# A change to a kernel

A Trainium2 kernel in raw Bass. Each change is traced through the code before it is run; then its result is given, and at the end why.

## The inputs

From the reference program:

~~~python
D_MODEL = 1024
BATCH = 1
SEQ = 512
DEPTH = 2
GRID_W = 64
CTX_LEN = 256
N_MIXERS = 2
BLK = 128
WINDOW = 128
ROPE_BASE = 10000.0
EPS = 1e-6
NEG_INF = -1e30
A_HEADS = 16
A_KV_HEADS = 4
A_GROUP = A_HEADS // A_KV_HEADS
A_HEAD_DIM = 64
A_WIDTH = A_HEADS * A_HEAD_DIM
A_KV_WIDTH = A_KV_HEADS * A_HEAD_DIM
A_IN = A_WIDTH + 2 * A_KV_WIDTH + A_WIDTH
B_HEADS = 16
B_NOPE = 64
B_ROPE = 32
B_V = 64
B_Q_RANK = 256
B_KV_RANK = 128
B_WIDTH = B_HEADS * B_V
B_IN = B_Q_RANK + B_KV_RANK + B_ROPE + B_WIDTH
CHUNK = 64
HEAD_DIM = 64
ROPE_THETA = 10000.0
A_Q_HEADS = (D_MODEL // 2) // HEAD_DIM
A_KV_HEADS_2 = A_Q_HEADS // 4
A_WINDOW = 128
A_PREV_CHUNKS = A_WINDOW // CHUNK
B_KEY_DIM = 128
B_VAL_DIM = 128
B_HEADS_2 = (D_MODEL // 2) // B_VAL_DIM
B_BLOCK = 32
C_HEADS = D_MODEL // HEAD_DIM
C_PREV_CHUNKS = 8
REL_CLIP = 128
D_FF = 2816
CONV_WIDTH = 3
A_Q_DIM = A_Q_HEADS * HEAD_DIM
A_KV_DIM = A_KV_HEADS_2 * HEAD_DIM
B_QK_DIM = B_HEADS_2 * B_KEY_DIM
ODD_IN = 3 * C_DIM
def setup_inputs(seed=0):
    out = dict(first_inputs(seed))
    for name, value in second_inputs(seed + 1).items():
        if name != "x":
            out[name + "_2"] = value
    return out
def setup_inputs(seed=0):
    import zlib
    import numpy as np
    out = dict(_drawn_inputs(seed))
    spreads = {}
    factors = {'norm_g_0': 4.621,
     'a_sinks_0': 8.0,
     'norm_g_1': 7.003,
     'b_q_norm_1': 8.0,
     'b_kv_norm_1': 4.59,
     'even_sinks_2': 8.0,
     'hgrn_norm_w_2': 3.477,
     'ffn_conv_b_2': 3.54}
    for name, (base, spread) in spreads.items():
        noise = np.random.default_rng([zlib.crc32(name.encode()), seed]).standard_normal(out[name].shape)
        drawn = base * np.exp(spread * noise) if base else spread * noise
        out[name] = __import__('jax').numpy.asarray(drawn.astype(out[name].dtype))
    for name, factor in factors.items():
        out[name] = (out[name] * factor).astype(out[name].dtype)
    return out
~~~

## The kernel

This version passes the check below. Parts that the changes do not touch are left out, as marked.

~~~python
from contextlib import ExitStack
import numpy as np
import concourse.bass as bass
from concourse import mybir
F32 = mybir.dt.float32
BF16 = mybir.dt.bfloat16
F32R = mybir.dt.float32r
U8 = mybir.dt.uint8
U32 = mybir.dt.uint32
ALU = mybir.AluOpType
ACT = mybir.ActivationFunctionType
AX_X = mybir.AxisListType.X
P = 128
D = 1024
KC = D // P
S = 512
C = 256
R = S + C
NT = S // P
# ... lines 20 to 41 left out
class Signal:
    def __init__(self, sem, name, values, final):
        self.sem, self.name, self.values, self.final, self.n = sem, name, values, final, 0
    def mark(self, *key):
        self.n += 1
        self.values[(self.name, key)] = self.n
        return self.sem, 1
    def __getitem__(self, key):
        key = key if isinstance(key, tuple) else (key,)
        if self.final:
            return self.sem, self.values[(self.name, key)]
        return self.sem, self.values.get((self.name, key), 1)
def build(nc, d, out, band_dram, values, final):
    ctx = ExitStack()
    with ctx:
        def sb(name, shape, dt=F32):
            return ctx.enter_context(nc.sbuf_tensor(name, shape, dt))
        def signal(name):
            return Signal(ctx.enter_context(nc.semaphore(name)), name, values, final)
        ps = ctx.enter_context(nc.psum_tensor("ps", [P, 8, 512], F32))
# ... lines 62 to 75 left out
        GB = over("GB", 0, 5120)
# ... lines 77 to 107 left out
        ctx.enter_context(nc.sbuf_tensor("regions", [P, max(overlays)], F32))
# ... lines 109 to 117 left out
        rotm = sb("rotm", [P, 2, P])
# ... lines 119 to 171 left out
        def rows(name, w, c0, n):
# ... lines 173 to 240 left out
        def ahead(act, key, more):
            upto = min(split_at[key] + more, len(split_keys) - 1)
            while split_done[0] <= upto:
                k = split_keys[split_done[0]]
                if split_done[0] >= SPLIT:
                    act.wait_ge(*grouped[values.get(("last use", split_keys[split_done[0] - SPLIT]), ())])
# ... lines 247 to 253 left out
        def claim(pe, b, *next_readers):
            for sgn, key in readers[b]:
                pe.wait_ge(*sgn[key])
            readers[b] = list(next_readers)
            return ps[:, b, :]
        def lin_bank(key):
            b = LIN[turn["lin"] % len(LIN)]
            turn["lin"] += 1
            values[("bank", key)] = b
            return b
# ... lines 264 to 268 left out
        def bank(key):
            return ps[:, values.get(("bank", key), 0), :]
# ... lines 271 to 281 left out
        def norm_square(act, st, k, src, rows):
            if k >= 2:
                act.wait_ge(*statted[st, k - 2])
            nc.scalar.activation(SQ[:, k % 2, 0:rows], src, ACT.Square).then_inc(*squared.mark(st, k))
# ... lines 286 to 303 left out
                nc.tensor.matmul(ps[:, values[("bank", "warm")], :], identb[:, :], maskb[:, :], start=True, stop=True)
# ... lines 305 to 314 left out
        def norm_spread(pe, st, nt, *next_readers):
            pe.wait_ge(*diag_made[st])
            for a, n in [(0, min(nt, 4))] + ([(4, nt - 4)] if nt > 4 else []):
                b = lin_bank(("rinv", st, a))
                claim(pe, b, *next_readers)
                for i in range(n):
                    ins = nc.tensor.matmul(ps[:, b, i * P:(i + 1) * P], STAT[:, 1, a + i:a + i + 1].to_broadcast([P, P]),
# ... lines 322 to 325 left out
        def score_span(A, r, i):
            tl = A["jobs"][r]["tiles"][i]
            n = 2 * (A["at"](r, i) % 2)
            return ps[:, n:n + 2, :].rearrange("p a b -> p (a b)")[:, tl["off"]:tl["off"] + tl["n"] * P]
        def att_scores(pe, A, r, i):
# ... lines 331 to 333 left out
            for b in (n, n + 1):
                claim(pe, b, (exp_made, (A["name"], r, i)))
# ... lines 336 to 341 left out
            for bk, ms in banks.items():
                for q, (c0, w, lhs, rhs) in enumerate(ms):
                    ins = nc.tensor.matmul(ps[:, bk, c0 % 512:c0 % 512 + w], lhs, rhs,
                                           start=(q == 0), stop=(q == len(ms) - 1), skip_group_check=True)
            ins.then_inc(*scores_made.mark(A["name"], r, i))
        def att_max(dve, A, r, i):
# ... lines 348 to 356 left out
            nc.vector.tensor_scalar(nb, MX[:, t % 4:t % 4 + 1], -A["scale"],
                                    NSINK[:, job["sink"]:job["sink"] + 1], ALU.mult, ALU.min)\
# ... lines 359 to 373 left out
        def att_rcp(dve, A, r):
# ... lines 375 to 377 left out
            if A["jobs"][r]["sink"] is not None:
                dve.wait_ge(*sink_made[A["name"], r])
                chain(dve, dve_step, nc.vector.tensor_tensor(SUM[:, a:a + 2, 0:nq], SUM[:, a:a + 2, 0:nq],
                                                             ESK[:, a:a + 2, 0:nq], ALU.add))
            nc.vector.reciprocal(RCP[:, a:a + 2, 0:nq], SUM[:, a:a + 2, 0:nq]).then_inc(*rcp_made.mark(A["name"], r))
        def att_spread(pe, A, r):
            key = ("bc", A["name"], r)
            b = t_bank(key)
            claim(pe, b, (bc_made, (A["name"], r)))
            pe.wait_ge(*rcp_made[A["name"], r])
            for i in range(A["jobs"][r]["nq"]):
                for h in (r - 1, r):
                    p0 = HD * (h % 2)
                    ins = nc.tensor.matmul(ps[p0:p0 + HD, b, i * P:(i + 1) * P],
# ... lines 392 to 394 left out
        def att_spread_keep(act, A, r):
# ... lines 396 to 399 left out
            nc.scalar.activation(A["bc"][:, 0:w], bank(("bc", A["name"], r))[:, 0:w], ACT.Copy)\
                .then_inc(*bc_made.mark(A["name"], r))
        def att_turn(pe, A, r, i):
            t = A["at"](r, i)
            pe.wait_ge(*exp_made[A["name"], r, i])
            for g, (first, blks, eng) in enumerate(A["jobs"][r]["tiles"][i]["lots"]):
                key = (A["name"], r, i, g)
                b = t_bank(("t",) + key)
                claim(pe, b, (pt_dve if eng == "dve" else pt_act, key))
                for q in range(len(blks)):
                    ins = nc.tensor.transpose(ps[:, b, q * P:(q + 1) * P],
                                              PB[:, t % 4, (first + q) * P:(first + q + 1) * P], ident[:, :])
                ins.then_inc(*turned.mark(*key))
        def att_keep(eng_name, A, r, i):
            for g, (first, blks, eng) in enumerate(A["jobs"][r]["tiles"][i]["lots"]):
# ... lines 415 to 423 left out
                src = bank(("t",) + key)[:, 0:len(blks) * P].rearrange("p (b q) -> p b q", q=P)
# ... lines 425 to 428 left out
        def att_pv(pe, A, r, q0, q1):
            n = len(A["jobs"][r]["pv"])
            if q0 == 0:
                claim(pe, 7, (o_made, (A["name"], A["jobs"][r]["pair"])))
# ... lines 433 to 436 left out
            for q in range(q0, q1):
                for h in (r - 1, r):
# ... lines 439 to 441 left out
                    ins = nc.tensor.matmul(ps[p0:p0 + HD, 7, a:z], v, PT[at][:, blk, q0_ + a:q0_ + z], start=(q == 0),
# ... lines 443 to 491 left out
        def att_pool(pool, A):
            for t in range(A["steps"]):
                if t in A["spread_at"]:
# ... lines 495 to 497 left out
                    nc.gpsimd.tensor_tensor(g, g, A["bc"][:, 0:g.shape[-1]], ALU.mult)\
# ... lines 499 to 570 left out
        def rope_products(dve, key, src, cos, sin, n, swap):
# ... lines 572 to 574 left out
            nc.vector.tensor_tensor(TMP[0:kp, 3, 0:n], src, cos, ALU.mult).then_inc(*dve_out.mark("cosed", *key))
            dve.wait_ge(*dve_out[("swapped",) + key])
            nc.vector.tensor_tensor(TMP[0:kp, 2, 0:n], TMP[0:kp, 2, 0:n], sin, ALU.mult)\
                .then_inc(*dve_out.mark("sinned", *key))
        def rope_sum(dve, key, dsts, n):
            dve.wait_ge(*dve_out[("sinned",) + key])
            for dst, p0, p1 in dsts:
                ins = nc.vector.tensor_tensor(dst, TMP[p0:p1, 2, 0:n], TMP[p0:p1, 3, 0:n], ALU.add)
# ... lines 583 to 607 left out
        e_i = part(15872, 2048).rearrange("p (t n) -> p t n", n=S)
# ... lines 609 to 623 left out
        def a_jobs():
            jobs = []
            for m in range(8):
                for seg in ("lat", "ctx"):
                    for hh in range(2):
# ... lines 629 to 632 left out
                        if seg == "lat":
                            for i in range(NT):
                                q = a_q2[m % 2][:, hh, i * P:(i + 1) * P]
                                lo, hi = max(i - 1, 0), min(i + 2, NT)
# ... lines 637 to 646 left out
                            pv += [(b, max(b - 1, 0) * P, min(b + 2, NT) * P, v(b)) for b in range(NT)]
# ... lines 648 to 661 left out
        def a_keep(dve, job, r):
# ... lines 663 to 666 left out
            chain(dve, dve_step, nc.vector.tensor_tensor(g, ps[:, 7, 0:nr], g, ALU.mult))
            two_parts(dve, a_oh[:, m, r0:r0 + nr], a_ol[:, m, r0:r0 + nr], g, ("A", (m, seg)))
        fill_at = {int(2.6 * f): f for f in range(len(fillers) + 1)}
        def a_fill_pe(pe, t):
# ... lines 671 to 673 left out
            if r and r % KC == 0:
                l, g, _ = fillers[r - KC]
                b = t_bank(("mods", l, g))
                claim(pe, b, (dve_out, ("mod", l, g)))
                pe.wait_ge(*dve_out["mrow", r - 1])
                for h in range(2):
                    ins = nc.tensor.matmul(ps[:, b, 8 * h:8 * h + 8], MROW[:, h * P:(h + 1) * P], sel8[:, :],
                                           start=True, stop=True)
                ins.then_inc(*grouped.mark("mods", l, g))
            if r < len(fillers):
                key = ("ada",) + fillers[r]
                b = t_bank(key)
                claim(pe, b, (dve_out, ("mrow", r)))
                landed_wait(pe, key)
                w, k = raw_slot(key), fillers[r][2]
                for j in range(4):
                    ins = nc.tensor.matmul(ps[32 * j:32 * j + 32, b, 0:256], SIL[:, k, :],
# ... lines 691 to 693 left out
        def a_fill_dve(dve, t):
# ... lines 695 to 697 left out
            if r and r % KC == 0:
                l, g, _ = fillers[r - KC]
                dve.wait_ge(*grouped["mods", l, g])
                src = bank(("mods", l, g))[:, 0:16].rearrange("p (h j s) -> p j h s", h=2, s=2)
                at = VCOL[f"ada_b_{l}"] + 8 * g
                for j in range(2):
                    ins = nc.vector.tensor_tensor(
                        MODS[:, l, 8 * g:8 * g + 8, j].rearrange("p (j h) -> p j h", h=2), src[:, :, :, j],
                        COL[:, at:at + 8].rearrange("p (j h) -> p j h", h=2), ALU.add)
                ins.then_inc(*dve_out.mark("mod", l, g))
            if r < len(fillers):
                key = ("ada",) + fillers[r]
                dve.wait_ge(*grouped[key])
                if fillers[r][2] == 0:
                    if r:
                        dve.wait_ge(*grouped["mods", *fillers[r - KC][:2]])
                    ins = nc.vector.tensor_copy(MROW[:, :], bank(key)[:, 0:256])
                else:
                    dve.wait_ge(*dve_out["mrow", r - 1])
                    ins = nc.vector.tensor_tensor(MROW[:, :], MROW[:, :], bank(key)[:, 0:256], ALU.add)
# ... lines 718 to 725 left out
        def b_jobs():
            jobs = []
            for m in range(16):
                p0 = HD * (m % 2)
                tiles = []
                for i in range(NT):
# ... lines 732 to 736 left out
                jobs.append({"nq": NT, "tiles": tiles, "pv": pv, "sink": None, "p0": p0, "pair": (m // 2, "lat")})
# ... lines 738 to 740 left out
        def b_keep(dve, job, r):
            g = b_gate(job)
            dve.wait_ge(*gated["B", r])
            nc.vector.tensor_tensor(g, ps[:, 7, :], g, ALU.mult).then_inc(*o_made.mark("B", job["pair"]))
        def b_prep_pe(pe, m, i):
            if i == 0:
                b = t_bank(("bq", m))
                claim(pe, b, (act_out, ("raw", "bq", m)))
                for k in range(2):
                    ins = nc.tensor.matmul(ps[0:96, b, :], b_uq[:, k, m * 96:(m + 1) * 96], b_cq[:, k, :],
                                           start=(k == 0), stop=(k == 1))
                ins.then_inc(*grouped.mark("bq", m))
            elif i < 3:
                a, n = ((0, S), (S, C))[i - 1]
                b = t_bank(("bk", m, a))
                claim(pe, b, (act_out, ("bk", m, a)))
                nc.tensor.matmul(ps[0:HD, b, 0:n], b_ukv[:, m * P:m * P + HD], b_ckv[:, a:a + n],
                                 start=True, stop=True).then_inc(*grouped.mark("bk", m, a))
        def b_prep_act(act, m, i):
            if i == 0:
# ... lines 761 to 763 left out
                nc.scalar.activation(b_raw[0:96, m % 2, :], bank(("bq", m))[0:96, :], ACT.Copy, scale=96 ** -0.5)\
                    .then_inc(*act_out.mark("raw", "bq", m))
            elif i < 3:
# ... lines 767 to 770 left out
                nc.scalar.activation(b_k[0:HD, m % 2, a:a + n], bank(("bk", m, a))[0:HD, 0:n], ACT.Copy)\
# ... lines 772 to 787 left out
        def e_jobs():
            jobs = []
            for m in range(4):
                for hh in range(2):
# ... lines 792 to 794 left out
                    for i in range(NT):
# ... lines 796 to 802 left out
                    for b in range(NT):
                        pv += [(b, b * P, (b + 1) * P, v(b))]
                        if b + 1 < NT:
                            pv += [(b, (b + 1) * P, (b + 2) * P, v(b))]
                    jobs.append({"nq": NT, "tiles": tiles, "pv": pv, "sink": 16 + 2 * m + hh, "p0": p0,
                                 "pair": (m, "lat")})
            return jobs
        def scaled_parts(dve, name, job, r, hi, lo):
            dve.wait_ge(*bc_made[name, r])
            chain(dve, dve_step, nc.vector.tensor_tensor(OT, ps[:, 7, :], BC, ALU.mult))
# ... lines 813 to 818 left out
        def o_jobs():
            jobs = []
            for m in range(16):
                p0 = HD * (m % 2)
                tiles = []
                for i in range(NT):
# ... lines 825 to 828 left out
                pv = [(b, b * P, S, o_v[:, b, m * HD:(m + 1) * HD]) for b in range(NT)]
                jobs.append({"nq": NT, "tiles": tiles, "pv": pv, "sink": None, "p0": p0, "pair": (m // 2, "lat")})
# ... lines 831 to 859 left out
        def o_wait(pe, r, i):
            if i == 0:
                pe.wait_ge(*pool_out["band low", r])
# ... lines 863 to 870 left out
        def sync_program(sp):
# ... lines 872 to 874 left out
            sp.wait_ge(consts_in, 16 * values.get("nconst", 1))
            for k in range(8):
                sp.dma_start(ada0(k), d["ada_w_0"][k * P:(k + 1) * P, 0:2 * D]).then_inc(ada_in[k // 2], 16)
            for n, (key, src, kc, w, _) in enumerate(panels):
                if n >= RAW:
# ... lines 880 to 882 left out
                    else:
                        sp.wait_ge(*grouped[values.get(("last use", last[0]), ())])
# ... lines 885 to 887 left out
            for t in range(NT):
                sp.dma_start(out[0, t * P:(t + 1) * P, :], OUTB[:, t * D:(t + 1) * D]).then_inc(stored, 16)
            sp.wait_ge(stored, 16 * NT)
        def gpsimd_program(pool):
# ... lines 892 to 901 left out
            nc.gpsimd.tensor_copy(ext[:, 0:384], ext[:, 384:385].to_broadcast([16, 384]))\
                .then_inc(*pool_out.mark("ext"))
            pool.wait_ge(*pool_out["ext"])
# ... lines 905 to 907 left out
            att_pool(pool, ATT_A)
            pool.wait_ge(*dve_out["roped", "aq", 7])
            pool.dma_start(ROPE[:, :, :], d["k_rope_b"]).then_inc(rope_in[1], 16)
            split_low(pool, ("a_o", 7))
            pool.wait_ge(*x_made["ao", 7, "ctx"])
            pool.dma_start(b_ukv, d["b_w_ukv_1"]).then_inc(heads_in, 16)
            pool.dma_start(b_uq, d["b_w_uq_1"].rearrange("(k p) n -> p k n", p=P)).then_inc(heads_in, 16)
            split_low(pool, ("b_g", 7))
            att_pool(pool, ATT_B)
            pool.wait_ge(*dve_out["roped", "bq", 15])
# ... lines 918 to 924 stand in the diff
            pool.wait_ge(*split_lo[("o_q", 7),])
            for m in range(16):
                if m >= 2:
                    pool.wait_ge(*scores_made["O", m - 2, 3])
                pool.dma_start(o_band[:, m % 2, :], band_row(m)).then_inc(band_in[m % 2], 16)
                pool.wait_ge(band_in[m % 2], 16 * (m // 2 + 1))
                nc.gpsimd.memset(o_band[64:P, m % 2, 448:512], NEG).then_inc(*pool_out.mark("band", m))
                pool.wait_ge(*pool_out["band", m])
                nc.gpsimd.tensor_copy(o_bh[:, m % 2, :], o_band[:, m % 2, :]).then_inc(*pool_out.mark("band high", m))
                pool.wait_ge(*pool_out["band high", m])
                nc.gpsimd.tensor_tensor(o_bl[:, m % 2, :], o_band[:, m % 2, :], o_bh[:, m % 2, :].bitcast(F32),
                                        ALU.subtract).then_inc(*pool_out.mark("band low", m))
                pool.wait_ge(*pool_out["band low", m])
# ... lines 938 to 949 left out
        def tensor_program(pe):
            pe.wait_ge(consts_in, 16 * values.get("nconst", 1))
            pe.wait_ge(*const_made["o3"])
            pe.wait_ge(*dve_out["vr_zero"])
            claim(pe, 7, (dve_out, ("cols",)))
            for t, vs in enumerate(VEC_TILES):
                k = sum(n for _, n in vs)
                ins = nc.tensor.transpose(ps[:, 7, t * P:t * P + k], VR[0:k, t, :], ident[0:k, 0:k])
            ins.then_inc(*vec_turned.mark(0))
            pe.wait_ge(rows_in, 16 * 6)
            for t in range(6):
                for hf in range(2):
                    b = lin_bank(("xt", t, hf))
                    claim(pe, b, (act_out if hf else dve_out, ("xt", t, hf)))
                    for c in range(4):
                        ins = nc.tensor.transpose(ps[:, b, c * P:(c + 1) * P],
# ... lines 966 to 969 left out
            claim(pe, lin_bank("ada0"), (act_out, ("mrow0",)))
            for k in range(8):
                if k % 2 == 0:
                    pe.wait_ge(ada_in[k // 2], 32)
                for g in range(4):
                    ins = nc.tensor.matmul(ps[32 * g:32 * g + 32, values[("bank", "ada0")], :], SIL[:, k, :],
# ... lines 976 to 981 left out
            claim(pe, 7, (dve_out, ("modcols",)))
            pe.wait_ge(*act_out["mrow0"])
            for c in range(4):
                ins = nc.tensor.matmul(ps[:, 7, 8 * c:8 * c + 8], mrow0[:, c * P:(c + 1) * P], sel8[:, :],
# ... lines 986 to 1003 left out
            for t in range(NT):
                for hf in range(2):
                    b = lin_bank(("out", t, hf))
                    claim(pe, b, (act_out if hf else dve_out, ("out", t)))
                    for c in range(4):
                        ins = nc.tensor.transpose(ps[:, b, c * P:(c + 1) * P],
# ... lines 1010 to 1018 left out
        def lin(pe, stage, key, m, h_, segs, *reader_of, ready=None, split=True):
# ... lines 1020 to 1025 left out
            for name, r0, nr in segs:
                gk = (stage, m, name)
                b = lin_bank(gk)
                claim(pe, b, *[f(m, name) for f in reader_of])
                if ready:
                    for k in range(8):
                        pe.wait_ge(*ready(k))
                        if split:
                            ins = split_product(ps[:, b, 0:nr], lambda k: (wh[:, k, :], wl[:, k, :]), h_(r0, nr), [k],
                                                k == 0, k == 7)
                        else:
                            ins = nc.tensor.matmul(ps[:, b, 0:nr], w[:, k, :], h_(r0, nr)(k), start=(k == 0), stop=(k == 7))
                elif split:
                    ins = split_product(ps[:, b, 0:nr], lambda k: (wh[:, k, :], wl[:, k, :]), h_(r0, nr), range(8))
                else:
                    for k in range(8):
                        ins = nc.tensor.matmul(ps[:, b, 0:nr], w[:, k, :], h_(r0, nr)(k), start=(k == 0), stop=(k == 7))
# ... lines 1043 to 1045 left out
        def lin_pair(pe, two, h_, segs, ready):
            outs = []
            for stage, key, m, reader_of in two:
                pe.wait_ge(*split_lo[key,])
                for name, r0, nr in segs:
                    b = lin_bank((stage, m, name))
                    claim(pe, b, reader_of(m, name))
                    outs.append((stage, key, m, name, r0, nr, b))
            for k in range(8):
                pe.wait_ge(*ready(k))
                for stage, key, m, name, r0, nr, b in outs:
                    wh, wl = parts_of(key)
                    ins = split_product(ps[:, b, 0:nr], lambda k: (wh[:, k, :], wl[:, k, :]), h_(r0, nr), [k],
# ... lines 1059 to 1063 left out
        def lin_rows(pe, stage, name, c, nn, tiles, reader):
            for t in tiles:
                claim(pe, lin_bank((stage, t)), reader(t))
            for hf in range(2):
# ... lines 1068 to 1070 left out
                for t in tiles:
                    b = values[("bank", (stage, t))]
                    hs = h_at(t * P, P)
                    ins = split_product(ps[:, b, 0:nn], lambda k: hs(4 * hf + k), lambda k: (wh[:, k, :], wl[:, k, :]),
# ... lines 1075 to 1100 left out
        def mixer_b_pe(pe):
# ... lines 1102 to 1118 left out
            for t in range(6):
                for hf in range(2):
                    b = lin_bank(("bv", t, hf))
                    claim(pe, b, (act_out if hf else dve_out, ("bv", t, hf)))
                    nc.tensor.matmul(ps[:, b, :], b_ckv[:, t * P:(t + 1) * P], wkv[:, hf * 8:hf * 8 + 8, HD:P],
# ... lines 1124 to 1138 left out
        def even_pe(pe):
# ... lines 1140 to 1149 left out
            for i in range(2):
                lin_rows(pe, f"ei{i}", "e_i", i, 256, range(4), lambda t: (act_out, (f"ei{i}", t)))
# ... lines 1152 to 1167 left out
        g_vb = GB[:, 0:1024].rearrange("p (b n) -> p b n", n=512)
        g_ke = GB[:, 1024:1536].rearrange("p (t n) -> p t n", n=P)
# ... lines 1170 to 1173 left out
        def hgrn_pe(pe):
            for n in range(4):
                b = lin_bank(("ket", n))
                claim(pe, b, (act_out, ("ket", n)))
                pe.wait_ge(*dve_out["ke", n])
                for t in range(NT):
                    ins = nc.tensor.transpose(ps[:, b, t * P:(t + 1) * P], e_f[:, n, t * P:(t + 1) * P], ident[:, :])
                ins.then_inc(*grouped.mark("ket", n))
                b = lin_bank(("gs", n))
                claim(pe, b, (dve_out, ("gs", n)))
                pe.wait_ge(*dve_out["kd", n])
                pe.wait_ge(*dve_out["qd", n])
                for t in range(NT):
                    ins = nc.tensor.matmul(ps[:, b, t * P:(t + 1) * P], e_kd[:, n, t * P:(t + 1) * P],
# ... lines 1188 to 1199 stand in the diff
                        norm_spread(pe, f"g{n - 1}", 4, (dve_out, ("hg_n", n - 1)))
                claim(pe, 7, (dve_out, ("go", n)))
                pe.wait_ge(*dve_out["gs", n])
                for t in range(NT):
                    nc.tensor.matmul(ps[:, 7, t * P:(t + 1) * P], e_i[:, t, n * P:(n + 1) * P], g_s[:, t, :],
                                     start=(t == 0), stop=False, skip_group_check=True)
                for t in range(NT):
                    pe.wait_ge(*dve_out["st", n, t])
                    for b4 in range(4):
                        b = 4 * t + b4
                        ins = nc.tensor.matmul(ps[:, 7, b * 32:(b + 1) * 32], g_st[:, b, :],
# ... lines 1211 to 1215 left out
        def ffn_pe(pe, l):
            before, after = ("s02", "s03") if l == 0 else ("s12", "s13")
            for what, i in ffn_order():
# ... lines 1219 to 1228 left out
                for m in range(8):
# ... lines 1230 to 1232 left out
                    b = lin_bank(gk)
                    claim(pe, b, (dve_out, ("part", l, i, m)))
                    for k in range(n):
# ... lines 1236 to 1238 left out
                        ins = split_product(ps[:, b, :], lambda k: (wh[:, k, :], wl[:, k, :]),
# ... lines 1240 to 1258 left out
        def copy_out(act, dst, key, done, func=ACT.Copy, scale=1.0, src=None):
            act.wait_ge(*grouped[key])
            nc.scalar.activation(dst, src if src is not None else bank(key)[:, 0:dst.shape[-1]], func, scale=scale)\
                .then_inc(*act_out.mark(*done))
        def scalar_program(act):
# ... lines 1264 to 1274 left out
            load(rotm[:, :, :], d["k_rot"])
# ... lines 1276 to 1281 left out
            values["nconst"] = nconst[0]
# ... lines 1283 to 1288 left out
            for t in range(6):
                act.wait_ge(*x_turned[t, 1])
                nc.scalar.activation(XC[:, 4:8, t * P:(t + 1) * P],
                                     bank(("xt", t, 1)).rearrange("p (c q) -> p c q", q=P), ACT.Copy)\
# ... lines 1293 to 1297 left out
            nc.scalar.activation(mrow0, bank("ada0"), ACT.Copy).then_inc(*act_out.mark("mrow0"))
# ... lines 1299 to 1302 left out
            for m in range(2):
                copy_out(act, raw[m % 2], ("ak", m, "lat"), ("raw", "ak", m))
                act.wait_ge(*grouped["ak", m, "ctx"])
                src = bank(("ak", m, "ctx"))
# ... lines 1307 to 1341 left out
            nc.scalar.activation(raw[0][96:P, :], bank(("kr", 0, "lat"))[96:P, :], ACT.Copy)\
                .then_inc(*act_out.mark("kr", "lat"))
            act.wait_ge(*grouped["kr", 0, "ctx"])
            for j in range(2):
                ins = nc.scalar.activation(b_k[64:96, j, S:R], bank(("kr", 0, "ctx"))[96:P, 0:C], ACT.Copy)
# ... lines 1347 to 1391 left out
            for i in range(2):
                ahead(act, ("e_i", i, 0), 2)
                for t in range(4):
                    copy_out(act, e_i[:, t, i * 256:(i + 1) * 256], (f"ei{i}", t), (f"ei{i}", t))
                ahead(act, ("e_i", i, 1), 3)
# ... lines 1397 to 1426 left out
            for t in range(NT):
                act.wait_ge(*x_turned["out", t, 1])
                nc.scalar.activation(OUTB[:, t * D + 512:(t + 1) * D], bank(("out", t, 1)), ACT.Copy)\
# ... lines 1430 to 1441 left out
        def high_parts(act, st, shift=None, l=None):
# ... lines 1443 to 1450 left out
        def hgrn_act_gates(act):
            for n in range(4):
                act.wait_ge(*dve_out["f", n])
                nc.scalar.activation(e_f[:, n, :], e_f[:, n, :], ACT.Ln).then_inc(*act_out.mark("lf", n))
            for n in range(4):
                act.wait_ge(*dve_out["lc", n])
                nc.scalar.activation(e_qb[:, n, :], e_cum[:, n, :], ACT.Exp).then_inc(*act_out.mark("ec", n))
                nc.scalar.activation(e_kd[:, n, :], e_cum[:, n, :], ACT.Exp, scale=-1.0).then_inc(*act_out.mark("enc", n))
                nc.scalar.activation(e_f[:, n, :], e_f[:, n, :], ACT.Exp).then_inc(*act_out.mark("elc", n))
        def hgrn_act(act):
# ... lines 1461 to 1467 stand in the diff
                    hgrn_square(act, n - 1)
            hgrn_square(act, 3)
        def hgrn_square(act, n):
            norm_act(act, f"g{n}", 1, lambda k: g_o, lambda k: dve_out["go", n], S)
            norm_sqrt(act, f"g{n}", 1, 4)
        def ffn_act(act, l):
            after = "s03" if l == 0 else "s13"
            ahead(act, ("up_u", l, 0), 2)
            def gelu(m):
# ... lines 1477 to 1485 left out
            for what, i in ffn_order():
                if what == "up":
# ... lines 1488 to 1490 left out
                    nc.scalar.activation(f_u[:, i % 2, :], bank((f"u{l}", i, "lat")), ACT.Copy)\
# ... lines 1492 to 1502 left out
        def vector_program(dve):
# ... lines 1504 to 1507 left out
            for t, vs in enumerate(VEC_TILES):
                k = sum(n for _, n in vs)
                ins = nc.vector.tensor_copy(COL[:, t * P:t * P + k], ps[:, 7, t * P:t * P + k])
            ins.then_inc(*dve_out.mark("cols"))
            dve.wait_ge(*dve_out["cols"])
            dve.wait_ge(consts_in, 16 * values.get("nconst", 1))
            nc.vector.tensor_copy(identb[:, :], ident[:, :])
            nc.vector.tensor_copy(flip[:, :], rotm[:, 1, :]).then_inc(*dve_out.mark("flip"))
            nc.vector.tensor_copy(maskb[:, :], maskf).then_inc(*dve_out.mark("masks"))
            nc.vector.tensor_copy(hmask[:, :], HM[:, :]).then_inc(*dve_out.mark("hmask"))
            nc.vector.tensor_scalar(NSINK[:, :], SINK[:, :], -1.0, None, ALU.mult).then_inc(*dve_out.mark("nsink"))
# ... lines 1519 to 1523 left out
            for t in range(6):
                dve.wait_ge(*x_turned[t, 0])
                nc.vector.tensor_copy(XC[:, 0:4, t * P:(t + 1) * P],
                                      bank(("xt", t, 0)).rearrange("p (c q) -> p c q", q=P))\
# ... lines 1528 to 1530 left out
            src = ps[:, 7, 0:32].rearrange("p (c g j) -> p g c j", g=4, j=2)
            for j in range(2):
                ins = nc.vector.tensor_tensor(
                    MODS[:, 0, 0:16, j].rearrange("p (g c) -> p g c", c=4), src[:, :, :, j],
                    COL[:, VCOL["ada_b_0"]:VCOL["ada_b_0"] + 16].rearrange("p (g c) -> p g c", c=4), ALU.add)
# ... lines 1536 to 1554 left out
            nc.vector.tensor_tensor(TMP[96:P, 2, :], TMP[96:P, 2, :], ROPE[96:P, 1, :], ALU.mult)
            chain(dve, dve_step, nc.vector.tensor_tensor(TMP[96:P, 3, :], raw[0][96:P, :], ROPE[96:P, 0, :], ALU.mult))
            for j in range(2):
                ins = nc.vector.tensor_tensor(b_k[64:96, j, 0:S], TMP[96:P, 2, :], TMP[96:P, 3, :], ALU.add)
            ins.then_inc(*dve_out.mark("krs"))
            norm_recip(dve, "nkv", 6)
            for a, n in ((0, S), (S, C)):
                dve.wait_ge(*rinv_made["nkv", a // P])
                ins = nc.vector.scalar_tensor_tensor(b_ckv[:, a:a + n], b_ckv[:, a:a + n], col("b_kv_norm_1", 0),
                                                     bank(("rinv", "nkv", a // P))[:, 0:n], ALU.mult, ALU.mult)
# ... lines 1565 to 1568 left out
            for k in range(2):
                nc.vector.scalar_tensor_tensor(b_cq[:, k, :], b_cq[:, k, :], col("b_q_norm_1", k),
                                               bank(("rinv", "nq", 0)), ALU.mult, ALU.mult)\
                    .then_inc(*dve_out.mark("cqn", k))
            for t in range(6):
                dve.wait_ge(*grouped["bv", t, 0])
                nc.vector.tensor_copy(b_v[:, t, 0:512], bank(("bv", t, 0))).then_inc(*dve_out.mark("bv", t, 0))
# ... lines 1576 to 1581 left out
            for k in range(8):
                nc.vector.scalar_tensor_tensor(XC[:, k, 0:S], XC[:, k, 0:S], col("final_g", k),
                                               bank(("rinv", "nf", 0)), ALU.mult, ALU.mult)\
# ... lines 1585 to 1592 left out
            for i in range(4):
                for t in range(4):
                    dve.wait_ge(*grouped[f"ov{i}", t])
                    nc.vector.tensor_copy(o_v[:, t, i * 256:(i + 1) * 256], bank((f"ov{i}", t))[:, 0:256])\
# ... lines 1597 to 1605 left out
            for t in range(NT):
                dve.wait_ge(*x_turned["out", t, 0])
                nc.vector.tensor_copy(OUTB[:, t * D:t * D + 512], bank(("out", t, 0))).then_inc(*dve_out.mark("out", t))
        def residual(dve, st, segs, l):
            for m in range(8):
                for j, (s, r0, nr) in enumerate(segs):
                    dve.wait_ge(*grouped[st, m, s])
                    nc.vector.scalar_tensor_tensor(XC[:, m, r0:r0 + nr], bank((st, m, s))[:, 0:nr],
                                                   MODS[:, l, 16 + m, j:j + 1], XC[:, m, r0:r0 + nr], ALU.mult, ALU.add)\
                        .then_inc(*(x_made.mark(st, m, s) if len(segs) == 2 else x_made.mark(st, m)))
        def gains(dve, l):
            chain(dve, dve_step, nc.vector.tensor_scalar(GS[:, :, :], MODS[:, l, 8:16, :], 1.0, None, ALU.add))
            for j in range(2):
                ins = nc.vector.tensor_tensor(GS[:, :, j], GS[:, :, j],
                                              COL[:, VCOL[f"norm_g_{l}"]:VCOL[f"norm_g_{l}"] + 8], ALU.mult)
            ins.then_inc(*dve_out.mark("modb", l))
            dve.wait_ge(*dve_out["modb", l])
        def normed_parts(dve, st, l=None, w=None):
            dve.wait_ge(*rinv_made[st, 0 if l is None else 4])
            segs = LAT if l is None else BOTH
            for k in range(9):
                if k < 8:
                    if k >= 2:
                        dve.wait_ge(*h_made[st, k - 2])
                    for j, (s, r0, nr) in enumerate(segs):
                        gain = col("norm_w_2", 8 * w + k) if l is None else GS[:, k, j:j + 1]
                        ins = nc.vector.scalar_tensor_tensor(SQ[:, k % 2, r0:r0 + nr], XC[:, k, r0:r0 + nr], gain,
                                                             bank(("rinv", st, 4 * j))[:, 0:nr], ALU.mult, ALU.mult)
                    ins.then_inc(*dve_out.mark("scaled", st, k))
                if k >= 1:
                    q = k - 1
                    dve.wait_ge(*act_out["hh", st, q])
                    for j, (s, r0, nr) in enumerate(segs):
# ... lines 1639 to 1641 left out
                        else:
                            ins = nc.vector.scalar_tensor_tensor(lo, t, MODS[:, l, q, j:j + 1], hi.bitcast(F32),
                                                                 ALU.add, ALU.subtract)
                    ins.then_inc(*h_made.mark(st, q))
        def keep_y(dve, st, key):
            for m in range(8):
                dve.wait_ge(*grouped[key(m)])
                nc.vector.tensor_copy(y_of[st][:, m, :], bank(key(m))).then_inc(*dve_out.mark("y", st, m))
        def add_y(dve, st, w):
            dve.wait_ge(*rinv_made[st, 0])
            for k in range(9):
                if k < 8:
                    nc.vector.scalar_tensor_tensor(y_of[st][:, k, :], y_of[st][:, k, :], col("norm_w_2", 8 * w + k),
                                                   bank(("rinv", st, 0)), ALU.mult, ALU.mult)\
                        .then_inc(*dve_out.mark("ynormed", st, k))
                if k >= 1:
                    dve.wait_ge(*dve_out["ynormed", st, k - 1])
                    nc.vector.tensor_tensor(XC[:, k - 1, 0:S], XC[:, k - 1, 0:S], y_of[st][:, k - 1, :], ALU.add)\
# ... lines 1660 to 1665 left out
        def even_dve(dve):
# ... lines 1667 to 1672 left out
            chain(dve, dve_step, nc.vector.tensor_tensor(LB[:, 0, :], LB[:, 1, :], LB[:, 2, :], ALU.add))
            chain(dve, dve_step, nc.vector.reciprocal(LB[:, 3, :], LB[:, 0, :]))
            chain(dve, dve_step, nc.vector.tensor_tensor(LB[:, 4, :], LB[:, 1, :], LB[:, 3, :], ALU.mult))
            chain(dve, dve_step, nc.vector.tensor_scalar(LB[:, 5, :], LB[:, 4, :], -1.0, 1.0, ALU.mult, ALU.add))
            for n in range(4):
                dve.wait_ge(*act_out["ef", n])
                nc.vector.tensor_scalar(e_f[:, n, :], e_f[:, n, :], LB[:, 5, n:n + 1], LB[:, 4, n:n + 1],
                                        ALU.mult, ALU.add).then_inc(*dve_out.mark("f0", n))
                dve.wait_ge(*dve_out["f0", n])
                nc.vector.tensor_scalar(e_kk[:, n, :], e_f[:, n, :], -1.0, 1.0, ALU.mult, ALU.add)\
                    .then_inc(*dve_out.mark("f", n))
            for n in range(4):
                dve.wait_ge(*act_out["lf", n])
                nc.vector.tensor_tensor_scan(e_cum[:, n, :], scan_mask[:, :], e_f[:, n, :], 0.0, ALU.mult, ALU.add)\
# ... lines 1687 to 1692 left out
            for n in range(4):
# ... lines 1694 to 1697 left out
                nc.vector.tensor_tensor(e_qb[:, n, :], bank(("eqb", n, "lat")), e_qb[:, n, :], ALU.mult)\
                    .then_inc(*dve_out.mark("qd", n))
                dve.wait_ge(*act_out["elc", n])
                nc.vector.tensor_tensor(e_kd[:, n, :], e_kd[:, n, :], e_kk[:, n, :], ALU.mult)\
                    .then_inc(*dve_out.mark("kd", n))
                nc.vector.tensor_tensor(e_f[:, n, :], e_f[:, n, :], e_kk[:, n, :], ALU.mult)\
# ... lines 1704 to 1708 left out
        def hgrn_dve(dve):
# ... lines 1710 to 1712 left out
            for n in range(4):
                for t in range(NT):
                    if t == 0:
# ... lines 1716 to 1718 left out
                        for tt in range(NT):
                            ins = nc.vector.copy_predicated(g_s[:, tt, :], hmask[:, :],
                                                            bank(("gs", n))[:, tt * P:(tt + 1) * P])
                        ins.then_inc(*dve_out.mark("gs", n))
                        chain(dve, dve_step, nc.vector.memset(g_st[:, 0, :], 0.0))
                    if t >= 1:
                        states(dve, n, t - 1)
                    if n and t == 1:
                        norm_recip(dve, f"g{n - 1}", 4)
                    if n and t == 2:
                        hgrn_gated(dve, n - 1)
                states(dve, n, 3)
                dve.wait_ge(*grouped["go", n])
# ... lines 1732 to 1747 stand in the diff
                                           ALU.mult, ALU.mult).then_inc(*dve_out.mark("hg_n", n))
            dve.wait_ge(*dve_out["hg_n", n])
# ... lines 1750 to 1756 stand in the diff
                    ins.then_inc(*dve_out.mark("st", n, t))
# ... lines 1758 to 1764 stand in the diff
                elif b != 14:
                    chain(dve, dve_step, ins)
        def ffn_dve(dve, l):
            cw, cb = f"conv_w{l}", "ffn_conv_b_2"
            y = y_of["s03" if l == 0 else "s13"]
            def conv(m):
                u, c = f_u[:, m % 2, :], f_c[:, m % 2, :]
                dve.wait_ge(*act_out["u", l, m])
                if m >= 2:
                    dve.wait_ge(*act_out["gelu", l, m - 2])
                chain(dve, dve_step, nc.vector.tensor_scalar(c, u, col(cw, 44 + m), col(cb, 22 * l + m),
                                                             ALU.mult, ALU.add))
                chain(dve, dve_step, nc.vector.scalar_tensor_tensor(c[:, 1:S], u[:, 0:S - 1], col(cw, 22 + m),
                                                                    c[:, 1:S], ALU.mult, ALU.add))
                nc.vector.scalar_tensor_tensor(c[:, 2:S], u[:, 0:S - 2], col(cw, m), c[:, 2:S],
                                               ALU.mult, ALU.add).then_inc(*dve_out.mark("conv", l, m))
            def gate(m):
                dve.wait_ge(*act_out["gelu", l, m])
                dve.wait_ge(*grouped[f"v{l}", m, "lat"])
                nc.vector.tensor_tensor(f_e[:, m % 2, :], bank((f"v{l}", m, "lat")), f_e[:, m % 2, :],
                                        ALU.mult).then_inc(*dve_out.mark("prod", l, m))
# ... lines 1786 to 1789 left out
            for what, i in ffn_order():
# ... lines 1791 to 1795 left out
                for m in range(8):
                    dve.wait_ge(*grouped[f"down{l}", i, m])
                    src = bank((f"down{l}", i, m))
                    if i == 0:
                        ins = nc.vector.tensor_copy(y[:, m, :], src)
                    else:
                        dve.wait_ge(*dve_out["part", l, i - 1, m])
                        ins = nc.vector.tensor_tensor(y[:, m, :], src, y[:, m, :], ALU.add)
# ... lines 1804 to 1882 left out
def program(nc, arrays, values, final):
# ... lines 1884 to 1886 left out
    build(nc, d, out, band, values, final)
def kernel(**inputs):
# ... lines 1889 to 1891 left out
    values = {}
    for final in (False, True):
        nc = bacc.Bacc("TRN2", target_bir_lowering=False, num_devices=1)
        program(nc, arrays, values, final)
    r = run(nc, [{f"in_{n}": v for n, v in arrays.items()}], core_ids=[0])
    return r.results[0]["out_0"]
~~~

## The check

Each version is built for the chip and then run in the instruction-level simulator with its race detector on. The run must end, and the outputs must be finite and agree with the reference within bounds. A version can fail by a data race, a semaphore race, a deadlock, NaN or inf, wrong values, a read of memory that it has not written, or a refusal by the build. The simulator fills memory that was never written with NaN and refuses most reads of bytes that still belong to an earlier tile.

## Change 1, to the kernel above

~~~diff
--- before.py
+++ after.py
@@ -918,7 +918,6 @@
             pool.dma_start(ROPE[:, :, :], d["k_rope_e"]).then_inc(rope_in[2], 16)
             split_low(pool, ("e_gb", 3))
             pool.wait_ge(*o_made["E", (3, "lat")])
-            hgrn_values(pool)
             split_low(pool, ("down", 0, 2, 7))
             pool.wait_ge(ext_in, 32)
             split_low(pool, ("o_q", 7))
@@ -1188,12 +1187,19 @@
                                            e_qb[:, n, t * P:(t + 1) * P], start=True, stop=True)
                 ins.then_inc(*grouped.mark("gs", n))
                 pe.wait_ge(*act_out["ket", n])
+                if n == 0:
+                    for i in range(2):
+                        pe.wait_ge(*act_out[f"ei{i}", 3])
+                for q in range(4):
+                    claim(pe, lin_bank(("gd", n, q)), (dve_out, ("st", n, 3)))
                 for t in range(NT):
-                    b = lin_bank(("gd", n, t))
-                    claim(pe, b, (dve_out, ("st", n, t)))
-                    pe.wait_ge(*pool_out["vb", n, t])
-                    nc.tensor.matmul(ps[:, b, :], g_ke[:, t, :], g_vb[:, t % 2, :], start=True, stop=True)\
-                        .then_inc(*grouped.mark("gd", n, t))
+                    for q in range(4):
+                        rows = slice(32 * q, 32 * q + 32)
+                        ins = nc.tensor.matmul(ps[:, values[("bank", ("gd", n, q))], t * P:(t + 1) * P], g_ke[rows, t, :],
+                                               e_i[rows, t, n * P:(n + 1) * P], start=True, stop=True,
+                                               tile_position=(32 * q, 0))
+                ins.then_inc(*grouped.mark("gd", n))
+                for t in range(NT):
                     if n and t == 1:
                         norm_stats(pe, f"g{n - 1}", 1, 4, 2)
                     if n and t == 2:
@@ -1461,7 +1467,7 @@
             for n in range(4):
                 act.wait_ge(*grouped["ket", n])
                 if n >= 1:
-                    act.wait_ge(*grouped["gd", n - 1, 3])
+                    act.wait_ge(*grouped["gd", n - 1])
                 nc.scalar.activation(g_ke[:, :, :], bank(("ket", n)).rearrange("p (t n) -> p t n", n=P), ACT.Copy)\
                     .then_inc(*act_out.mark("ket", n))
                 if n:
@@ -1732,16 +1738,6 @@
                 nc.vector.tensor_copy(g_o, ps[:, 7, :]).then_inc(*dve_out.mark("go", n))
             norm_recip(dve, "g3", 4)
             hgrn_gated(dve, 3)
-        def hgrn_values(pool):
-            for n in range(4):
-                for t in range(NT):
-                    pool.wait_ge(*act_out[f"ei{n // 2}", t])
-                    if n or t >= 2:
-                        pool.wait_ge(*(grouped["gd", n, t - 2] if t >= 2 else grouped["gd", n - 1, t + 2]))
-                    for b in range(4):
-                        ins = nc.gpsimd.tensor_scalar(g_vb[:, t % 2, b * P:(b + 1) * P], e_i[:, t, n * P:(n + 1) * P],
-                                                      rotm[:, 0, b:b + 1], None, ALU.mult)
-                    ins.then_inc(*pool_out.mark("vb", n, t))
         def hgrn_gated(dve, n):
             dve.wait_ge(*rinv_made[f"g{n}", 0])
             nc.vector.scalar_tensor_tensor(g_rec, g_o, col("hgrn_norm_w_2", n), bank(("rinv", f"g{n}", 0)),
@@ -1750,7 +1746,7 @@
             chain(dve, dve_step, nc.vector.tensor_tensor(g_rec, g_rec, e_gb[:, n, :], ALU.mult))
             two_parts(dve, e_oh[1][:, n, :], e_ol[1][:, n, :], g_rec, ("hg", n))
         def states(dve, n, t):
-            dve.wait_ge(*grouped["gd", n, t])
+            dve.wait_ge(*grouped["gd", n])
             for b4 in range(4):
                 b = 4 * t + b4
                 if b == 15:
@@ -1758,7 +1754,7 @@
                     dve.wait_ge(*dve_out["st", n, t])
                     return
                 ins = nc.vector.scalar_tensor_tensor(g_st[:, b + 1, :], g_st[:, b, :], blk_decay[:, n, b:b + 1],
-                                                     bank(("gd", n, t))[:, b4 * P:(b4 + 1) * P], ALU.mult, ALU.add)
+                                                     bank(("gd", n, b4))[:, t * P:(t + 1) * P], ALU.mult, ALU.add)
                 if b4 == 3:
                     ins.then_inc(*dve_out.mark("st", n, t))
                     dve.wait_ge(*dve_out["st", n, t])
~~~

### Trace

**Step 1. The hunks.**
- Pool program: `hgrn_values(pool)` goes; `split_low` up to `("down", 0, 2, 7)` follows the `o_made["E", (3, "lat")]` wait directly.
- `hgrn_pe`: waits on `ei0`/`ei1` at n=0; four `lin_bank` claims under `("gd", n, q)`; sixteen K=32 matmuls reading `g_ke[rows]` and `e_i[rows]`; one mark `("gd", n)`. The `vb` wait goes.
- `hgrn_act`: its `g_ke` reuse wait becomes `grouped["gd", n - 1]`.
- `hgrn_values` is deleted, with the writes to `g_vb` and the marks `vb`.
- `states`: the wait becomes `grouped["gd", n]`, and the operand is bank `("gd", n, b4)`, columns of `t`.

**Step 2. Are the products the same?**
Before, bank `("gd", n, t)` held, in columns `b*P:(b+1)*P`, `g_ke[:, t, :]` transposed times `e_i[:, t, n*P:(n+1)*P]` scaled by `rotm[:, 0, b:b+1]`. The contents of `k_rot` are not printed. `GRID`-independent constants give `B_BLOCK = 32`, and `states` indexes decays by `b = 4 * t + b4`, sixteen blocks over 512 rows, so a column that selects rows 32b to 32b+31 fits. Now bank q, columns `t*P`, holds the product over rows 32q..32q+31 of tile t.
First trip: b=0 reads bank `("gd", n, 0)` columns 0:128. Middle trip: t=1, b4=2, b=6 reads bank q=2 columns 128:256, rows 64..95 of tile 1. Last: t=3, b4=2, b=14 reads bank q=2 columns 384:512; b=15 returns. The transposed indexing matches on both sides, provided the unseen mask is the plain 0/1 block selector.

**Step 3. Are the operands legal?**
`g_ke[rows, t, :]` is 32 by 128 and `e_i[rows, t, ...]` is 32 by 128, both starting at 32q. The output is 128 partitions by 128 columns. Row position 32q equals the operands' start partition, and the output starts at partition 0, so column position 0. The Trainium skill's tensor-engine page asks exactly for this match at 0/32/64/96. `e_i` was already a matmul operand in the `go` product with `g_s`, and `g_ke` was already the stationary operand. Their common dtype is suggested by `regions` being F32; the definition of `part` is left out.

**Step 4. Does the local name `rows` break a call?**
`rows` is also a function in `build`. The assignment makes it local to `hgrn_pe` only. No printed line of `hgrn_pe` calls `rows(...)`; lines 1211 to 1215 are unseen.

**Step 5. PSUM: row tiles and flags.**
Can two row tiles write one bank at once? The Trainium skill's PSUM page says different row tiles may not. Row tile q writes only the bank claimed for q, and four consecutive `lin_bank` calls give four different banks as long as LIN has at least four entries. For t=0..3 bank q receives four matmuls, all from row tile q. Each has `start=True`, which clears the bits of the whole bank but not the data. Nothing accumulates there afterwards, so the earlier columns keep their values. The `go` group that does accumulate sits in bank 7.

**Step 6. Does one increment cover sixteen matmuls?**
The mark rides on t=3, q=3. Row tiles may overlap, yet the tensor-engine page states that matmuls finish in program order even across tiles and that one increment on the last is sound. DVE thus reads after all sixteen have landed, and no DVE read meets a write of a `gd` bank.

**Step 7. Who orders the reads of `e_i`?**
Previously `pool_out["vb", n, t]` carried this. Now `pe.wait_ge(*act_out[f"ei{i}", 3])` for i=0 and 1. ACT issues those copies at t=0,1,2,3 and is strict FIFO with increments at completion, so the t=3 mark counts the earlier ones. Columns for n=0,1 come from i=0 and those for n=2,3 from i=1; all are covered at n=0. The later `go` read inherits it. These ACT copies stand before `hgrn_act`, whose `ket` mark PE already awaits, so no new cycle arises.

**Step 8. Reuse of `g_ke`.**
ACT at n≥1 waits `grouped["gd", n - 1]`, marked after all reads of `g_ke` for n-1. Names agree: `mark("gd", n)` and `grouped["gd", n]`. The other old users, in `hgrn_values`, are gone.

**Step 9. Claims and release.**
Each gd bank names `(dve_out, ("st", n, 3))`. For q=3 the last read is b=11, before `st(n, 3)`; for q=0..2 it is b=12, 13, 14. The `st(n, 3)` mark hangs on the b=14 instruction. So the next claimant follows every read.

**Step 10. Can the longer holding of four banks deadlock?**
This is the sharpest question: `norm_stats` and `norm_spread` for n-1 come after the gd claims, and DVE needs them before `states(n, 3)`. If either took a bank just claimed for gd n, PE would wait on `st(n, 3)` while DVE waits in `norm_recip` or `hgrn_gated`.
The rotation within n is ket, gs, gd0..gd3, then at most stats and rinv, if stats takes one bank by `lin_bank`. With a LIN of six, stats lands on ket's bank (reader ACT `ket`) and rinv on gs's bank (reader DVE `gs`), both already served. With seven (banks 0 to 6, as 7 is used apart): n=0 takes ket 0, gs 1, gd 2-5; n=1 takes ket 6, gs 0, gd 1-4, stats 5, rinv 6; n=2 takes ket 0, gs 1, gd 2-5, stats 6, rinv 0; n=3 takes ket 1, gs 2, gd 3-6, stats 0, rinv 1.
At n=1, stats on 5 waits `st(0, 3)`, which DVE reaches with gd 0 alone. At n=2, gs on 1 waits `st(1, 3)`, and DVE has by then its stats and rinv for g0. At n=3, stats on 0 waits `hg_n 1`, done in DVE's n=2. No cycle. With five or fewer banks, and stats taking one of them, a hang would follow. LIN's definition is left out; only bank 7 appears as a fixed bank in the printed linear stages, which suits seven.

**Step 11. Pool running earlier.**
What did `hgrn_values` hold back? Its waits on `ei` and `gd` no longer delay `split_low`. The high side in `ahead` waits on the `("last use", ...)` mark of the panel SPLIT places earlier, and `split_lo` is a separate signal; the body of `split_low` is unseen. The `o_band` writes still follow `split_lo[("o_q", 7),]`, whose panel comes after `("down", 0, 2, 7)`. `g_vb` is no longer written or read, so no stale read of it arises.

**Step 12. Weighing.**
Products, keys, operands and release marks agree. The riskiest new access is the set of row-tiled writes into four held banks, closed by `claim(pe, lin_bank(("gd", n, q)), (dve_out, ("st", n, 3)))` and the last-matmul mark. The residual risk is a hang if LIN were short, and less so a builder rule on row tiles. The forecast is a pass.

Verdict before the run: it passes the check (chance of passing: 82 in 100).

### Result

The version passed the check. It also gave the right result on a Trainium2 chip.

## Why change 1 passed

A near version failed with a data race:

~~~text
PsumBankConflict: PSUM bank conflict (core 0): DVE READ(ps) and the earlier PE WRITE(ps) both use PSUM bank 6, partitions 0-31, and nothing orders them: the earlier instruction is PE instruction #4946 and engine DVE is only synchronized with PE instructions through #4937.
Prior Instruction I-6858 :  PE Matmult out=[dt.float32@ps_set+3456:[[4096, 128], [1, 128]]] in=[dt.float32@ARENA_set+17408:[[18688, 32], [1, 128]], dt.float32@GB_set+1408:[[5120, 32], [1, 128]]] start_tensor_calc=True stop_tensor_calc=True tile_size=(32, 128) tile_position=(0, 0) 
[cut]
~~~

From that version to this one:

~~~diff
--- before.py
+++ after.py
@@ -1199,5 +1199,6 @@
                                                e_i[rows, t, n * P:(n + 1) * P], start=True, stop=True,
                                                tile_position=(32 * q, 0))
-                    ins.then_inc(*grouped.mark("gd", n, t))
+                ins.then_inc(*grouped.mark("gd", n))
+                for t in range(NT):
                     if n and t == 1:
                         norm_stats(pe, f"g{n - 1}", 1, 4, 2)
@@ -1467,5 +1468,5 @@
                 act.wait_ge(*grouped["ket", n])
                 if n >= 1:
-                    act.wait_ge(*grouped["gd", n - 1, 3])
+                    act.wait_ge(*grouped["gd", n - 1])
                 nc.scalar.activation(g_ke[:, :, :], bank(("ket", n)).rearrange("p (t n) -> p t n", n=P), ACT.Copy)\
                     .then_inc(*act_out.mark("ket", n))
@@ -1746,5 +1747,5 @@
             two_parts(dve, e_oh[1][:, n, :], e_ol[1][:, n, :], g_rec, ("hg", n))
         def states(dve, n, t):
-            dve.wait_ge(*grouped["gd", n, t])
+            dve.wait_ge(*grouped["gd", n])
             for b4 in range(4):
                 b = 4 * t + b4
~~~

The delicate point is the transposed bank layout. Bank `("gd", n, q)` now collects columns `t*P:(t+1)*P` for every t, so one bank is still being written after its first columns are ready. `states` at t=0 already reads `bank(("gd", n, b4))[:, t * P:(t + 1) * P]` from all four banks. What keeps this right is the single `ins.then_inc(*grouped.mark("gd", n))` after all sixteen matmuls, with `dve.wait_ge(*grouped["gd", n])` in `states`.

The near version marked `("gd", n, t)` after each t, and `states` waited for that t only. Its message fits. `ps_set+3456` is bank 6, column 384, so t=3; partition rows 32 at position (0, 0) give q=0; `ARENA_set+17408` minus 15872 is 1536, so n=0. DVE was ordered only through #4937. With consecutive numbering that is #4946 minus 9, the t=0, q=3 matmul, so likely the t=0 read met the t=3 write. The columns differ, but the bank is shared.

The rule comes from the message and from the Trainium skill's PSUM page: TensorE writing and VectorE reading one bank and quadrant together collide, even at disjoint columns. The near version on a chip: not run.

The trace in hindsight. The forecast was right. Step 6 decided it: one mark on the last matmul, so "DVE thus reads after all sixteen have landed". Step 9's release count (b=11, then 12, 13, 14) recounts correctly.

Step 10 is false in "n=0 takes ket 0, gs 1, gd 2-5": the message puts n=0, q=0 in bank 6. The rotation's start was a guess. Its no-cycle argument shifts with that start, still assuming seven banks.

The pass settles the open doubts for this build and run: LIN's length, the mask in `k_rot` (step 2), operand dtype (step 3), the unseen lines of `hgrn_pe` (step 4) and `split_low` (step 11). Those steps rested on left-out lines.

To carry over. When matmul results are regrouped so that one PSUM bank gathers columns of several loop trips, check that the reader waits for the last write into that bank, not merely for the columns it reads.
